# Transformer block: gated convolution, two mixture-of-experts layers, grouped head-pair attention

A Trainium2 kernel in raw Bass, and a series of changes to it. Each change is traced through the code, then its result is given.

The kernel keeps 512 tokens of width 1024 in `X` and sends them through a gated depthwise convolution with layer norm and `w_out`, a mixture-of-experts layer, attention over eight head pairs, and a second mixture-of-experts layer. SP issues the loads of weights and expert blocks, Pool gathers and scatters token rows, ACT evaluates activations and rounds operands to F32R leading parts, DVE forms trailing parts and updates, and PE runs the matmuls into eight PSUM banks. Most SBUF buffers are placed at fixed offsets, so later stages reuse the bytes of earlier ones. All ordering between engines comes from counted semaphores: producers increment with `then_inc`, consumers wait with `wait_ge`, and `Steps` does the same inside one engine. Expert blocks run in pairs, with the trip count `last` and the flag `two` for the last pair's second block loaded from routing results.

## The inputs

The reference program's inputs, by name, type and shape:

~~~text
x: float32 [1, 512, 1024]
a_norm: float32 [1, 1024]
a_w_in: float32 [1, 1024, 2048]
a_b_in: float32 [1, 2048]
a_w_dw: float32 [1, 31, 1024]
a_b_dw: float32 [1, 1024]
a_ln_g: float32 [1, 1024]
a_ln_b: float32 [1, 1024]
a_w_out: float32 [1, 1024, 1024]
a_b_out: float32 [1, 1024]
kv_norm: float32 [1024]
w_kv: float32 [1024, 6144]
b_norm: float32 [1, 1024]
b_w_q: float32 [1, 1024, 3072]
b_w_o: float32 [1, 1024, 1024]
ffn_norm: float32 [2, 1024]
router_group: float32 [2, 1024, 4]
router_expert: float32 [2, 4, 1024, 4]
w_gate: float32 [2, 16, 1024, 512]
w_up: float32 [2, 16, 1024, 512]
w_down: float32 [2, 16, 512, 1024]
final_norm: float32 [1024]
~~~

## The kernel

This version passes the check below. Parts that the changes do not touch are left out, as marked.

~~~python
from contextlib import ExitStack
import concourse.bass as bass
from concourse import mybir
ALU = mybir.AluOpType
ACT = mybir.ActivationFunctionType
AX = mybir.AxisListType.X
F32 = mybir.dt.float32
F32R = mybir.dt.float32r
BF16 = mybir.dt.bfloat16
U16 = mybir.dt.uint16
U32 = mybir.dt.uint32
I32 = mybir.dt.int32
P = 128
D = 1024
T = 512
NT = T // P
KT = D // P
CONV = 31
PAD = CONV - 1
HEAD = 64
NP_HEADS = D // HEAD // 2
NG = 3
E = 16
EG = 4
F = 512
FT = F // P
EPS = 1e-6
MAXC = T // P
XB = 8
SLOTS = E + XB
NOWHERE = 8 * T
BIG = 1e30
NU = 3
POOL_TAPS = 11
GLU_AT = 8
NPROD = 4
KV_ORDER = ([(1, 0), (1, 1), (1, 2), (0, 0), (1, 3), (0, 1)] + [(1, kt) for kt in range(4, KT)]
            + [(0, kt) for kt in range(2, KT)])
Q_READY = KV_ORDER.index((1, KT - 1)) + 1
V_NORM = {"a": 0, "f0": 8, "kv": 16, "q": 24, "f1": 32}
NORM_COLS = 40
PREV, OWN, PHASE, OWN_T, PREV_T, PHASE_T = range(6)
C_BIN, C_BDW, C_LNG, C_LNB, C_WDW = 0, 16, 24, 32, 40
CONV_COLS = C_WDW + KT * CONV
class Steps:
    def __init__(self, eng, sem):
        self.eng, self.sem, self.n, self.base = eng, sem, 0, 0
    def mark(self, ins):
        ins.then_inc(self.sem, 1)
        self.n += 1
    def wait(self, back=0):
        self.eng.wait_ge(self.sem, self.base + self.n - back)
    def step(self, ins):
        self.mark(ins)
        self.wait()
    def enter(self, i, per):
        self.base = i * per + 0
        self.saved, self.per = self.n, per
    def leave(self, trips):
        assert self.n - self.saved == self.per, (self.n - self.saved, self.per)
        self.base = 0
        self.n = self.saved + self.per * trips
class Count:
    def __init__(self, sem, keys, per):
        self.sem = sem
        self.before = {k: sum(per[:i]) for i, k in enumerate(keys)}
    def at(self, key, n):
        return self.before[key] + n
def build_program(nc, a):
    x, out = a["x"], a["out"]
    xn_dram = [nc.dram_tensor(f"xn_dram{l}", (T, D), F32).ap() for l in range(2)]
    y_dram = [nc.dram_tensor(f"y_dram{l}", (2 * T, D), F32).ap() for l in range(2)]
    with ExitStack() as ctx:
        def sb(name, shape, dt=F32):
            return ctx.enter_context(nc.sbuf_tensor(name, shape, dt))
        def sem(name):
            return ctx.enter_context(nc.semaphore(name))
        base = (nc.sbuf_base + 63) // 64 * 64
        def at(name, kib, shape, dt=F32):
            return nc.alloc_sbuf_tensor_at(name, shape, dt, offset=base + int(kib * 1024))
        X = at("X", 0, [P, NT, D])
        HT = at("HT", 16, [P, KT, T])
        HTQ = at("HTQ", 32, [P, KT, T])
        WR = at("WR", 48, [P, 6 * 4096])
        WO = at("WO", 144, [P, KT, D])
        SC = at("SC", 176, [P, 7680])
# ... lines 87 to 90 left out
        rstd = at("rstd", 207.53125, [P, NT])
        idle = at("idle", 207.5625, [P, 1])
        tick = at("tick", 207.59375, [P, 1])
        spare = at("spare", 207.625, [P, 16])
        wgh, wuh = at("wgh", 16, [P, KT, F], F32R), at("wuh", 144, [P, KT, F], F32R)
        wgl = [at(f"wgl{b}", 48 + 16 * b, [P, KT, F], F32R) for b in range(2)]
        wul = [at(f"wul{b}", 80 + 16 * b, [P, KT, F], F32R) for b in range(2)]
        xgh = [at(f"xgh{b}", 160 + 4 * b, [P, KT, P], F32R) for b in range(2)]
        xgl = [at(f"xgl{b}", 168 + 4 * b, [P, KT, P], F32R) for b in range(2)]
        HTh, HTl = at("HTh", 16, [P, KT, T], F32R), at("HTl", 32, [P, KT, T], F32R)
        HQh, HQl = at("HQh", 48, [P, KT, T], F32R), at("HQl", 64, [P, KT, T], F32R)
        wraw = at("wraw", 80, [P, NU, KT * P])
        wh, wl = at("wh", 92, [P, NU, KT * P], F32R), at("wl", 104, [P, NU, KT * P], F32R)
        oT = at("oT", 116, [P, KT, T])
        KQ = at("KQ", 132, [P, 4, NG, T])
        Vs = at("Vs", 156, [P, NG, NT, 2, P])
        rope_ab = at("rope_ab", 168, [P, 4, T])
        Pm2 = at("Pm", 176, [P, 3840])
        QKh = at("QKh", 176, [P, 2, NG, T], F32R)
# ... lines 110 to 112 left out
        NM = at("NM", 202.5, [P, 16])
        vT = at("vT", 203.5, [P, T])
        PS = [ctx.enter_context(nc.psum_tensor(f"PS{b}", [P, 512], F32)) for b in range(8)]
# ... lines 116 to 131 left out
        XN = {"a": cut(HTQf, 0, NT, D), "f0": cut(HTQf, 0, NT, D), "f1": cut(HTQf, 0, NT, D),
# ... lines 133 to 135 left out
        W_U = PAD + T
# ... lines 137 to 260 left out
        v_steps, p_steps = sem("v_steps"), sem("p_steps")
        win_in = [sem(f"win_in{b}") for b in range(2)]
        u_mm = [sem(f"u_mm{b}") for b in range(2)]
        sig_done = [sem(f"sig_done{b}") for b in range(2)]
        glu_done = [sem(f"glu_done{b}") for b in range(2)]
        pool_conv = [sem(f"pool_conv{b}") for b in range(2)]
        conv_done = [sem(f"conv_done{b}") for b in range(2)]
        bout_added, mean_mm, ln_d, ln_sq, var_mm = (sem(s) for s in ("bout_added", "mean_mm", "ln_d", "ln_sq", "var_mm"))
        lnvar_ready, lnstd_ready, ln_n, silu_done, wout_mm = (sem(s) for s in ("lnvar_ready", "lnstd_ready", "ln_n", "silu_done", "wout_mm"))
        conv_init, prod_done = sem("conv_init"), sem("prod_done")
        L2 = range(2)
        xn_stored = Count(sem("xn_stored"), L2, [NT * 16] * 2)
        rt_in = Count(sem("rt_in"), L2, [16] * 2)
        iota_done = Count(sem("iota_done"), L2, [4] * 2)
        src_ready = Count(sem("src_ready"), L2, [1] * 2)
        logit_mm = Count(sem("logit_mm"), L2, [1] * 2)
        gdiff = Count(sem("gdiff"), L2, [1] * 2)
        gexp_done = Count(sem("gexp_done"), L2, [2] * 2)
        both_ready = Count(sem("both_ready"), L2, [1] * 2)
# ... lines 280 to 314 left out
        def _(sp):
            for n in range(NT):
                sp.dma_start(X[:, n, :], x[0, n * P:(n + 1) * P, :]).then_inc(x_in[n], 16)
            for b in range(2):
                sp.dma_start(w_in_sb[b].rearrange("p a b c -> p (a b c)"), a["w_in"][b]).then_inc(win_in[b], 16)
            def expert_load(l, j, b, dst, name, s):
                src = a[name][bass.ds(j, 1), :, :].rearrange("e p n -> (e p) n") if not isinstance(j, int) else a[name][j]
                sp.dma_start(dst[b].rearrange("p a b -> p (a b)"), src).then_inc(s[l][b], 16)
            for c in range(2, KT):
                sp.wait_ge(u_mm[c % 2], c // 2)
                sp.dma_start(w_in_sb[c % 2].rearrange("p a b c -> p (a b c)"), a["w_in"][c]).then_inc(win_in[c % 2], 16)
                if c == 2:
                    expert_load(0, 1, 1, wg, "w_gate", wg_in)
                if c in (3, 4):
                    expert_load(0, c - 3, c - 3, wu, "w_up", wu_in)
                if c == 5:
                    expert_load(0, 0, 0, wd, "w_down", wd_in)
                if c == 6:
                    sp.dma_start(WO[:, :, :], a["w_out"]).then_inc(wout_in, 16)
            for b in range(2):
                sp.wait_ge(u_mm[b], KT // 2)
            expert_load(0, 0, 0, wg, "w_gate", wg_in)
            sp.wait_ge(bout_added, NT)
            expert_load(0, 1, 1, wd, "w_down", wd_in)
            def moe_sp(l):
                for n in range(NT):
                    sp.wait_ge(xn_ready.sem, xn_ready.at(f"f{l}", n + 1))
                    sp.dma_start(xn_dram[l][n * P:(n + 1) * P, :], XN[f"f{l}"][:, n, :]).then_inc(xn_stored.sem, 16)
                if l == 1:
                    for b in range(2):
                        expert_load(1, E + b, b, wg, "w_gate", wg_in)
                        expert_load(1, E + b, b, wu, "w_up", wu_in)
                    expert_load(1, E + 1, 1, wd, "w_down", wd_in)
                    expert_load(1, E, 0, wd, "w_down", wd_in)
                sp.wait_ge(routed.sem, routed.at(l, 1))
                last = sp.value_load(last_i[0:1, 0:1], min_val=E // 2 - 1, max_val=(E + XB) // 2 - 1)
                two = sp.value_load(two_i[0:1, 0:1], min_val=0, max_val=1)
                seconds = sp.value_load(two_i[0:1, 1:2], min_val=E // 2 * 16, max_val=(E + XB) // 2 * 16)
                before = sp.value_load(last_i[0:1, 1:2], min_val=E // 2 - 2, max_val=(E + XB) // 2 - 2)
                def expert_loads(i, bs, uses):
                    for b in bs:
                        j = sp.value_load(blk_e[0:1, bass.ds(2 * i + b, 1)], min_val=0, max_val=E - 1) + l * E
                        for dst, name, s, used in ((wg, "w_gate", wg_in, gate_mm), (wu, "w_up", wu_in, up_mm), (wd, "w_down", wd_in, down_mm)):
                            sp.wait_ge(used[l], uses + b)
                            expert_load(l, j, b, dst, name, s)
                with sp.Fori(1, last) as i:
                    expert_loads(i, (0, 1), 2 * i - 1)
                expert_loads(last, (0,), 2 * before + 1)
                with sp.If(two > 0):
                    expert_loads(last, (1,), 2 * before + 1)
                sp.wait_ge(y_stored[l][0], (last + 1) * 16)
                sp.wait_ge(y_stored[l][1], seconds)
                for n in range(NT):
                    for k in range(2):
                        sp.dma_start(yg[k][:, n, :], y_dram[l][k * T + n * P:k * T + (n + 1) * P, :]).then_inc(y_back[n], 16)
            moe_sp(0)
            def unit(src, s):
                sp.dma_start(wraw[:, s, :], src).then_inc(wu_raw[s], 16)
            for m in range(NU):
                unit(a["w_qkv"][m], m)
            sp.dma_start(rope_t[:, :, :], a["rope"]).then_inc(att_const, 16)
            sp.wait_ge(xT_ready.sem, xT_ready.at("kv", KT))
            sp.dma_start(masks[:, :, :].rearrange("p a b -> p (a b)"), a["masks"]).then_inc(att_const, 16)
            with sp.Fori(0, NP_HEADS - 1) as i:
# ... lines 379 to 394 left out
        def _(pool):
# ... lines 396 to 403 left out
            for n in range(NT):
                pool.wait_ge(xn_ready.sem, xn_ready.at("a", n + 1))
                nc.gpsimd.tensor_tensor(X[:, n, :], X[:, n, :], b_out_sb, ALU.add).then_inc(bout_added, 1)
            for c in range(POOL_TAPS - 2):
                steps.mark(nc.gpsimd.memset(accp[0][:, c:c + 1], 0.0))
# ... lines 409 to 424 left out
            def moe_pool(l):
# ... lines 426 to 436 left out
                def gather(b, n):
# ... lines 438 to 442 left out
                    pool.indirect_dma_start(xg[b], None, xn_dram[l], bass.IndirectOffsetOnAxis(ap=scol[b], axis=0),
                                            bounds_check=T - 1, oob_is_err=False).then_inc(gathered[l][b], 16)
                def scatter(b, n):
                    nc.gpsimd.tensor_copy(dcol[b], slot_ids[:, bass.ds(2 * n + b, 1)]).then_inc(dcol_done[l], 1)
# ... lines 447 to 449 left out
                    pool.indirect_dma_start(y_dram[l], bass.IndirectOffsetOnAxis(ap=dcol[b], axis=0), yst[b], None,
                                            bounds_check=2 * T - 1, oob_is_err=False).then_inc(y_stored[l][b], 16)
                pool.wait_ge(src_ready.sem, src_ready.at(l, 1))
                for b in range(2):
                    gather(b, 0)
                def stored(n):
                    for b in range(2):
                        pool.wait_ge(y_stored[l][b], n * 16)
                    nc.gpsimd.tensor_tensor(spare[:, 7:8], ident[:, 0:1], ident[:, 0:1], ALU.mult).then_inc(y_free[l], 1)
                def pair(i, more):
# ... lines 460 to 497 left out
        def _(act):
# ... lines 499 to 504 left out
            def norm_act(k):
                def square(n):
                    if k == "a":
                        act.wait_ge(x_in[n], 16)
                    else:
                        act.wait_ge(x_upd.sem, x_upd.at(k, n + 1))
                    nc.scalar.activation(XN[k][:, n, :], X[:, n, :], ACT.Square, accum_out=ss[:, n:n + 1]).then_inc(sq_done.sem, 1)
                square(0)
                for n in range(NT):
                    if n + 1 < NT:
                        square(n + 1)
                    act.wait_ge(var_ready.sem, var_ready.at(k, n + 1))
                    nc.scalar.activation(rstd[:, n:n + 1], ss[:, n:n + 1], ACT.Sqrt).then_inc(std_ready.sem, 1)
                if k == "out":
                    return
                if k == "kv":
                    for s in range(NU):
                        leading(s, 16, s, None)
                    for q, kt in KV_ORDER:
                        act.wait_ge(xT_ready.sem, xT_ready.at(k, kt + 1))
                        if not q:
                            act.wait_ge(ht_dve.sem, ht_dve.at(k, KV_ORDER.index((1, kt)) + 1))
                        dst, v = (HQh, V_NORM["q"]) if q else (HTh, V_NORM["kv"])
                        nc.scalar.activation(dst[:, kt, :], PS[kt][:, :], ACT.Copy, scale=vn[:, v + kt:v + kt + 1]).then_inc(ht_act.sem, 1)
                    return
                for kt in range(KT):
                    if kt % 2 == 0:
                        act.wait_ge(xT_ready.sem, xT_ready.at(k, kt + 1))
                        nc.scalar.activation(HT[:, kt, :], PS[kt][:, :], ACT.Copy, scale=vn[:, V_NORM[k] + kt:V_NORM[k] + kt + 1]).then_inc(ht_act.sem, 1)
            act.wait_ge(const_in, 48)
            for c, s in enumerate(y_done):
                nc.scalar.activation(spare[:, 4 + c:5 + c], ident[:, 0:1], ACT.Copy).then_inc(s, 1)
            norm_act("a")
            act.wait_ge(cvec_in, 16)
            def sigmoid(b, n):
                act.wait_ge(u_mm[b], n + 1)
                act.wait_ge(glu_done[b], n + 1)
                nc.scalar.activation(sig[b], PS[2 * b + 1][:, :], ACT.Sigmoid,
                                     bias=cv[:, bass.ds(2 * n + b + (C_BIN + KT), 1)]).then_inc(sig_done[b], 1)
            def products(b, i, ahead):
                act.wait_ge(glu_done[b], i + 2)
                for t in range(POOL_TAPS):
                    before = (POOL_TAPS - 1 - t) // NPROD * NPROD + t
                    if t >= NPROD:
                        act.wait_ge(p_steps, (2 * i + b + 1) * (POOL_TAPS - 2) + max(1, t - NPROD))
                    elif before == POOL_TAPS - 1:
                        act.wait_ge(pool_conv[1 - b], i + (b + 1))
                    else:
                        act.wait_ge(p_steps, (2 * i + b) * (POOL_TAPS - 2) + before)
                    tap = CONV - POOL_TAPS + t
                    nc.scalar.activation(ctap[t % NPROD], upad[b][:, tap:tap + T], ACT.Copy,
                                         scale=cv[:, bass.ds((2 * i + b) * CONV + (C_WDW + tap), 1)]).then_inc(prod_done, 1)
                    if ahead and t == 2:
                        sigmoid(*ahead)
            sigmoid(0, 0)
            with act.Fori(0, KT // 2 - 1) as i:
                products(0, i, (1, i))
                products(1, i, (0, i + 1))
            products(0, KT // 2 - 1, (1, KT // 2 - 1))
            products(1, KT // 2 - 1, None)
            for c in range(KT):
                act.wait_ge(ln_d, c + 1)
                if c >= 2:
                    act.wait_ge(var_mm, c - 1)
                nc.scalar.activation(lnsq[c % 2], HTQ[:, c, :], ACT.Square).then_inc(ln_sq, 1)
            act.wait_ge(lnvar_ready, 1)
            nc.scalar.activation(lnstd, lnstd, ACT.Sqrt).then_inc(lnstd_ready, 1)
            for c in range(KT):
                act.wait_ge(ln_n, c + 1)
                nc.scalar.activation(HTQ[:, c, :], HTQ[:, c, :], ACT.Silu, bias=cv[:, C_LNB + c:C_LNB + c + 1],
                                     scale=cv[:, C_LNG + c:C_LNG + c + 1]).then_inc(silu_done, 1)
            def moe_act(l):
                norm_act(f"f{l}")
                act.wait_ge(gdiff.sem, gdiff.at(l, 1))
                nc.scalar.activation(gexp, gexp, ACT.Exp).then_inc(gexp_done.sem, 1)
                nc.scalar.activation(pick, pick, ACT.Exp).then_inc(gexp_done.sem, 1)
                def lead(src, dst, w_in, done, n):
                    act.wait_ge(w_in, n * 16)
                    for q in range(2):
                        kts = slice(q * KT // 2, (q + 1) * KT // 2)
                        nc.scalar.activation(dst[:, kts, :], src[:, kts, :], ACT.Copy).then_inc(done, 1)
                def gate_lead(b, n, used):
                    if used is not None:
                        act.wait_ge(gate_mm[l], used)
                    lead(wg[b], wgh, wg_in[l][b], gh_done[l], n)
                def up_lead(b, n, used):
                    if used is not None:
                        act.wait_ge(up_mm[l], used)
                    lead(wu[b], wuh, wu_in[l][b], uh_done[l], n)
                def rows_lead(b, n):
                    act.wait_ge(xgT_done[l][b], n)
                    nc.scalar.activation(xgh[b][:, :, :], xgT[b], ACT.Copy).then_inc(xh_done[l], 1)
                gate_lead(0, 1, None)
                up_lead(0, 1, None)
                for b in range(2):
                    rows_lead(b, 1)
                act.wait_ge(routed.sem, routed.at(l, 1))
                two = act.value_load(two_i[0:1, 0:1], min_val=0, max_val=1)
                last = act.value_load(last_i[0:1, 0:1], min_val=E // 2 - 1, max_val=(E + XB) // 2 - 1)
                def pair(i, more):
                    def silu_gate(b):
                        act.wait_ge(gate_mm[l], 2 * i + (b + 1))
                        act.wait_ge(hid_done[l], 2 * i + (b + 1))
                        nc.scalar.activation(sil, PS[0][:, :], ACT.Silu).then_inc(sil_done[l], 1)
                    def store_y(b):
                        act.wait_ge(down_mm[l], 2 * i + (b + 1))
                        act.wait_ge(y_free[l], i + 1)
                        nc.scalar.activation(yst[b][:, 0:512], PS[3][:, :], ACT.Copy)
                        nc.scalar.activation(yst[b][:, 512:1024], PS[4][:, :], ACT.Copy).then_inc(y_done[l], 1)
                    silu_gate(0)
                    if more:
                        gate_lead(1, i + 1, 2 * i + 1)
                        up_lead(1, i + 1, 2 * i + 1)
                        silu_gate(1)
                        gate_lead(0, i + 2, 2 * i + 2)
                        rows_lead(0, i + 2)
                        up_lead(0, i + 2, 2 * i + 2)
                        store_y(0)
                        rows_lead(1, i + 2)
                        store_y(1)
                    else:
                        with act.If(two > 0):
                            gate_lead(1, i + 1, 2 * i + 1)
                            up_lead(1, i + 1, 2 * i + 1)
                            silu_gate(1)
                        store_y(0)
                        with act.If(two > 0):
                            store_y(1)
                with act.Fori(0, last) as i:
                    pair(i, True)
                pair(last, False)
            moe_act(0)
            def leading(s, n, m, used):
                act.wait_ge(wu_raw[s], n)
                if used is not None:
                    act.wait_ge(unit_mm, used)
                nc.scalar.activation(wh[:, s, :], wraw[:, s, :], ACT.Copy).then_inc(wh_done, 1)
            norm_act("kv")
            act.wait_ge(att_init, 1)
            with act.Fori(0, NP_HEADS) as i:
                def copy_leading(h):
# ... lines 646 to 652 left out
                    if h == 0:
                        act.wait_ge(rope_done, 12 * i + 10)
                        nc.scalar.activation(QKh[0:HEAD, 1, 0:2, :], Kh[h][0:HEAD, 0:2, :], ACT.Copy)
                        act.wait_ge(rope_done, 12 * i + 11)
                        nc.scalar.activation(QKh[0:HEAD, 1, 2, :], Kh[h][0:HEAD, 2, :], ACT.Copy).then_inc(hi_done, 1)
                    else:
                        nc.scalar.activation(QKh[0:HEAD, 1, :, :], Kh[h][0:HEAD, :, :], ACT.Copy).then_inc(hi_done, 1)
                for u in range(9):
                    g = u - 6
                    if g >= 0:
                        act.wait_ge(unit_mm, 9 * i + (u + 1))
                        if g > 0:
                            act.wait_ge(v_mm, 3 * i + g)
                        nc.scalar.activation(vT[:, :], PS[2 + g % 2][:, :], ACT.Copy).then_inc(vT_done, 1)
                    leading(u % NU, 48 * i + 16 * (u // NU + 2), u, 9 * i + (u + 1))
                    if u == 5:
# ... lines 669 to 671 left out
                    if g >= 0:
                        act.wait_ge(v_mm, 3 * i + (g + 1))
                        nc.scalar.activation(Vs[:, g, :, :, 0:HEAD], PS[2 + g % 2][:, :].rearrange("p (n h d) -> p n h d", n=NT, h=2),
                                             ACT.Copy).then_inc(v_done, 1)
                for h in range(2):
                    for k in range(4):
# ... lines 678 to 681 left out
            for c in range(KT):
                nc.scalar.activation(HQh[:, c, :], oT[:, c, :], ACT.Copy).then_inc(oTh_done, 1)
            for m in range(9 * NP_HEADS + NU, 9 * NP_HEADS + KT):
                leading(m % NU, 16 * (m // NU + 1), m, m - NU + 1)
# ... lines 686 to 688 left out
        def _(dve):
            steps = Steps(dve, v_steps)
            V = nc.vector
# ... lines 692 to 695 left out
            def norm_dve(k, update=None):
# ... lines 697 to 714 left out
                if k == "kv":
                    for s in range(NU):
                        trailing(s, s + 1)
                    for n, (q, kt) in enumerate(KV_ORDER):
                        dst, hi, v = (HQl, HQh, V_NORM["q"]) if q else (HTl, HTh, V_NORM["kv"])
                        dve.wait_ge(ht_act.sem, ht_act.at(k, n + 1))
                        V.scalar_tensor_tensor(dst[:, kt, :], PS[kt][:, :], vn[:, v + kt:v + kt + 1], hi[:, kt, :].bitcast(F32),
                                               ALU.mult, ALU.subtract).then_inc(ht_dve.sem, 1)
                else:
                    for kt in range(1, KT, 2):
                        dve.wait_ge(xT_ready.sem, xT_ready.at(k, kt + 1))
                        V.tensor_scalar(HT[:, kt, :], PS[kt][:, :], vn[:, V_NORM[k] + kt:V_NORM[k] + kt + 1], None, ALU.mult).then_inc(ht_dve.sem, 1)
            dve.wait_ge(const_in, 48)
            norm_dve("a")
# ... lines 729 to 732 left out
            def gated(b, n):
                dve.wait_ge(sig_done[b], n + 1)
                dve.wait_ge(pool_conv[b], n + 1)
                V.scalar_tensor_tensor(upad[b][:, PAD:PAD + T], PS[2 * b][:, :], cv[:, bass.ds(2 * n + b + C_BIN, 1)], sig[b],
                                       ALU.add, ALU.mult).then_inc(glu_done[b], 1)
            def taps(b, i, ahead):
# ... lines 739 to 749 left out
                dve.wait_ge(pool_conv[b], i + 2)
                V.tensor_tensor(HTQ[:, bass.ds(2 * i + b, 1), :].rearrange("p a b -> p (a b)"), accv[0], accp[b], ALU.add).then_inc(conv_done[b], 1)
            gated(0, 0)
            with dve.Fori(0, KT // 2 - 1) as i:
                steps.enter(i, per)
                taps(0, i, (1, i))
                taps(1, i, (0, i + 1))
                steps.leave(KT // 2 - 1)
            taps(0, KT // 2 - 1, (1, KT // 2 - 1))
            taps(1, KT // 2 - 1, None)
            dve.wait_ge(mean_mm, 1)
            for b in range(2):
                dve.wait_ge(conv_done[b], KT // 2 + 1)
            for c in range(KT):
                V.tensor_tensor(HTQ[:, c, :], HTQ[:, c, :], PS[4][:, :], ALU.subtract).then_inc(ln_d, 1)
            dve.wait_ge(var_mm, KT)
            V.tensor_scalar(lnstd, PS[5][:, :], EPS, None, ALU.add).then_inc(lnvar_ready, 1)
            dve.wait_ge(lnstd_ready, 1)
            steps.step(V.reciprocal(lnstd, lnstd))
            dve.wait_ge(ln_d, KT)
            for c in range(KT):
                V.tensor_tensor(HTQ[:, c, :], HTQ[:, c, :], lnstd, ALU.mult).then_inc(ln_n, 1)
            def projected(n, mm, k):
                for h in range(2):
                    dve.wait_ge(mm, 2 * n + h + 1)
                    ins = V.tensor_tensor(X[:, n, h * 512:(h + 1) * 512], X[:, n, h * 512:(h + 1) * 512], PS[2 * n + h][:, :], ALU.add)
                    steps.mark(ins) if h == 0 else ins.then_inc(x_upd.sem, 1)
                steps.wait()
                dve.wait_ge(x_upd.sem, x_upd.at(k, n + 1))
            def combined(n, l):
                dve.wait_ge(y_back[n], 32 * (l + 1))
                steps.step(V.scalar_tensor_tensor(X[:, n, :], yg[0][:, n, :], wt[0][:, n, :], X[:, n, :], ALU.mult, ALU.add))
                V.scalar_tensor_tensor(X[:, n, :], yg[1][:, n, :], wt[1][:, n, :], X[:, n, :], ALU.mult, ALU.add).then_inc(x_upd.sem, 1)
                dve.wait_ge(x_upd.sem, x_upd.at(("kv", "out")[l], n + 1))
            dve.wait_ge(bout_added, NT)
            norm_dve("f0", lambda n: projected(n, wout_mm, "f0"))
            def bc(ap, *shape):
                return ap.to_broadcast(list(shape))
            def first_max(values, top1, onehot, scratch):
                steps.step(V.tensor_reduce(top1, values, AX, ALU.max))
                steps.step(V.tensor_tensor(onehot, values, bc(top1, P, NT, EG), ALU.is_equal))
                steps.step(V.tensor_tensor(onehot, onehot, tie_w.rearrange("p (a b) -> p a b", a=1).to_broadcast([P, NT, EG]), ALU.mult))
                steps.step(V.tensor_reduce(scratch, onehot, AX, ALU.max))
                steps.step(V.tensor_tensor(onehot, onehot, bc(scratch, P, NT, EG), ALU.is_equal))
            def routing(l):
# ... lines 795 to 827 left out
                first_max(tmp4, top[1], esel[1], pick)
                V.tensor_tensor(pick, top[1], top[0], ALU.subtract).then_inc(gdiff.sem, 1)
                for k in range(2):
                    steps.mark(V.tensor_tensor(hot[k], gsel[:, :, :].rearrange("p n (g o) -> p n g o", o=1).to_broadcast([P, NT, EG, EG]),
# ... lines 832 to 839 left out
                def spread(ap, pat, *shape, **kw):
                    return ap.rearrange(pat, **kw).to_broadcast(list(shape))
# ... lines 842 to 872 left out
                steps.mark(V.tensor_copy(blk_e[:, 0:E], eidx))
                steps.mark(V.tensor_copy(blk_e[:, E:E + XB], blk_f))
                for q in range(4):
                    steps.mark(V.tensor_scalar(half4[:, q:q + 1], nover, float(2 * q), None, ALU.is_gt))
                    steps.mark(V.tensor_scalar(parity[:, q:q + 1], nover, float(2 * q), None, ALU.is_equal))
                steps.wait()
                steps.mark(V.tensor_reduce(gadd[:, 0:1], parity, AX, ALU.add))
                steps.step(V.tensor_reduce(nover, half4, AX, ALU.add))
                steps.mark(V.tensor_copy(two_i[:, 0:1], gadd[:, 0:1]))
                steps.step(V.tensor_tensor(gadd[:, 1:2], gadd[:, 0:1], nover, ALU.add))
                steps.mark(V.tensor_scalar(two_i[:, 1:2], gadd[:, 1:2], float(E // 2 - 1), 16.0, ALU.add, ALU.mult))
                steps.mark(V.tensor_scalar(last_i[:, 1:2], nover, float(E // 2 - 2), None, ALU.add))
                V.tensor_scalar(last_i[:, 0:1], nover, float(E // 2 - 1), None, ALU.add).then_inc(routed.sem, 1)
                dve.wait_ge(slots_mm.sem, slots_mm.at(l, 1))
                steps.step(V.tensor_copy(found, PS[2][:, 0:4 * SLOTS].rearrange("p (s c) -> p s c", s=4)))
                steps.mark(V.scalar_tensor_tensor(src_f, found[:, 1, :], float(P), found[:, 2, :], ALU.mult, ALU.add))
                steps.step(V.tensor_scalar(found[:, 0, :], found[:, 0, :], float(-NOWHERE), float(NOWHERE), ALU.mult, ALU.add))
                steps.step(V.tensor_tensor(src_f, src_f, found[:, 0, :], ALU.add))
                steps.mark(V.tensor_copy(src_ids, src_f))
                V.scalar_tensor_tensor(slot_ids, found[:, 3, :], float(T), src_f, ALU.mult, ALU.add).then_inc(src_ready.sem, 1)
                dve.wait_ge(gexp_done.sem, gexp_done.at(l, 2))
                steps.mark(V.tensor_reduce(gsum, gexp, AX, ALU.add))
# ... lines 895 to 898 left out
            def moe_dve(l):
# ... lines 900 to 902 left out
                gain = vn[:, V_NORM[f"f{l}"]:V_NORM[f"f{l}"] + KT]
                def trail(raw, hi, lo, lead_done, done, m):
                    for q in range(2):
                        kts = slice(q * KT // 2, (q + 1) * KT // 2)
                        dve.wait_ge(lead_done, 2 * m + (q + 1))
                        V.tensor_tensor(lo[:, kts, :], raw[:, kts, :], hi[:, kts, :].bitcast(F32), ALU.subtract).then_inc(done, 1)
                def gate_trail(b, m):
                    trail(wg[b], wgh, wgl[b], gh_done[l], gl_done[l], m)
                def up_trail(b, m):
                    trail(wu[b], wuh, wul[b], uh_done[l], ul_done[l], m)
                def copy_xgT(b, n):
                    dve.wait_ge(xgT_mm[l][b], n)
                    for q in range(2):
                        ins = V.tensor_tensor(xgT[b][:, 4 * q:4 * q + 4, :], PS[5 + q][:, :].rearrange("p (a b) -> p a b", a=4),
                                              gain[:, 4 * q:4 * q + 4].rearrange("p (a o) -> p a o", o=1).to_broadcast([P, 4, P]), ALU.mult)
                    ins.then_inc(xgT_done[l][b], 1)
                def rows_trail(b, m):
                    dve.wait_ge(xh_done[l], m + 1)
                    V.tensor_tensor(xgl[b][:, :, :], xgT[b], xgh[b][:, :, :].bitcast(F32), ALU.subtract).then_inc(xl_done[l], 1)
                gate_trail(0, 0)
                for b in range(2):
# ... lines 924 to 928 left out
                    def hidden(b):
                        dve.wait_ge(sil_done[l], 2 * i + (b + 1))
                        dve.wait_ge(up_mm[l], 2 * i + (b + 1))
                        V.tensor_tensor(hid, PS[1][:, :], sil, ALU.mult).then_inc(hid_done[l], 1)
                    def copy_hidT(b):
                        dve.wait_ge(hT_mm[l], 2 * i + (b + 1))
                        if b == 1:
                            dve.wait_ge(down_mm[l], 2 * i + 1)
                        V.tensor_copy(hidT.rearrange("p a b -> p (a b)"), PS[2][:, :]).then_inc(hidT_done[l], 1)
# ... lines 938 to 965 left out
            def trailing(s, m):
                dve.wait_ge(wh_done, m)
                V.tensor_tensor(wl[:, s, :], wraw[:, s, :], wh[:, s, :].bitcast(F32), ALU.subtract).then_inc(wl_done, 1)
            norm_dve("kv", lambda n: combined(n, 0))
            dve.wait_ge(att_const, 32)
            per = 2 * 5 + 2 * 1 + 2 * 1
            with dve.Fori(0, NP_HEADS) as i:
# ... lines 973 to 1011 left out
                for h in range(2):
                    O = PS[3 - h]
# ... lines 1014 to 1020 left out
            for c in range(KT):
                dve.wait_ge(oTh_done, c + 1)
                V.tensor_tensor(HQl[:, c, :], oT[:, c, :], HQh[:, c, :].bitcast(F32), ALU.subtract).then_inc(oTl_done, 1)
            for m in range(9 * NP_HEADS + NU, 9 * NP_HEADS + KT):
                trailing(m % NU, m + 1)
# ... lines 1026 to 1029 left out
        def _(pe):
            M = nc.tensor
            def norm_pe(k):
                if k in ("f0", "f1"):
                    pe.wait_ge(x_upd.sem, x_upd.at(k, NT))
                for n in range(NT):
                    pe.wait_ge(xn_ready.sem, xn_ready.at(k, n + 1))
                    for kt in range(KT):
                        ins = M.transpose(PS[kt][:, n * P:(n + 1) * P], XN[k][:, n, kt::KT], ident[:, :])
                        if n == NT - 1:
                            ins.then_inc(xT_ready.sem, 1)
            def normed(k):
                n = Q_READY if k == "kv" else KT // 2
                pe.wait_ge(ht_act.sem, ht_act.at(k, n))
                pe.wait_ge(ht_dve.sem, ht_dve.at(k, n))
            pe.wait_ge(const_in, 48)
            norm_pe("a")
            normed("a")
            with pe.Fori(0, KT // 2) as i:
                for b in range(2):
                    pe.wait_ge(win_in[b], (i + 1) * 16)
                    pe.wait_ge(glu_done[b], i + 1)
# ... lines 1052 to 1054 left out
                    ins.then_inc(u_mm[b], 1)
            pe.wait_ge(conv_init, 1)
            for c in range(KT):
                pe.wait_ge(conv_done[c % 2], c // 2 + 2)
                ins = M.matmul(PS[4][:, :], onesf, HTQ[:, c, :], start=c == 0, stop=c == KT - 1)
            ins.then_inc(mean_mm, 1)
            for c in range(KT):
                pe.wait_ge(ln_sq, c + 1)
                M.matmul(PS[5][:, :], onesf, lnsq[c % 2], start=c == 0, stop=c == KT - 1).then_inc(var_mm, 1)
            pe.wait_ge(wout_in, 16)
            pe.wait_ge(lnvar_ready, 1)
            for c in range(KT):
                pe.wait_ge(silu_done, c + 1)
                for n in range(NT):
                    for h in range(2):
                        ins = M.matmul(PS[2 * n + h][:, :], HTQ[:, c, n * P:(n + 1) * P], WO[:, c, h * 512:(h + 1) * 512],
                                       start=c == 0, stop=c == KT - 1)
                        if c == KT - 1:
                            ins.then_inc(wout_mm, 1)
            def moe_pe(l):
                norm_pe(f"f{l}")
                normed(f"f{l}")
                pe.wait_ge(rt_in.sem, rt_in.at(l, 16))
                for n in range(NT):
                    for kt in range(KT):
                        ins = M.matmul(PS[0][:, n * (EG + E):(n + 1) * (EG + E)], HT[:, kt, n * P:(n + 1) * P], rt[:, kt, :],
# ... lines 1081 to 1096 left out
                def transpose_rows(b, n):
                    pe.wait_ge(gathered[l][b], n * 16)
                    if b == 1 or not isinstance(n, int):
                        pe.wait_ge(xgT_done[l][1 - b], n - 1 if b == 0 else n)
                    for kt in range(KT):
                        ins = M.transpose(PS[5 + kt // 4][:, (kt % 4) * P:(kt % 4 + 1) * P], xg[b][:, kt::KT], ident[:, :])
                    ins.then_inc(xgT_mm[l][b], 1)
                for b in range(2):
                    transpose_rows(b, 1)
                def project(dst, b, m, hi, lo, ready):
                    pe.wait_ge(xl_done[l], m + 1)
                    for kt in range(KT):
# ... lines 1109 to 1114 left out
                def pair(i, more):
                    def gate(b):
                        if b == 1:
                            pe.wait_ge(sil_done[l], 2 * i + 1)
                        project(PS[0][:, :], b, 2 * i + b, wgh, wgl[b], gl_done[l]).then_inc(gate_mm[l], 1)
                    def up(b):
                        project(PS[1][:, :], b, 2 * i + b, wuh, wul[b], ul_done[l]).then_inc(up_mm[l], 1)
                    def transpose_hidden(b):
                        pe.wait_ge(hid_done[l], 2 * i + (b + 2))
                        for ft in range(FT):
                            ins = M.transpose(PS[2][:, ft * P:(ft + 1) * P], hid[:, ft::FT], ident[:, :])
                        ins.then_inc(hT_mm[l], 1)
                    def down(b):
                        pe.wait_ge(wd_in[l][b], (i + 1) * 16)
                        pe.wait_ge(hidT_done[l], 2 * i + (b + 1))
                        pe.wait_ge(y_done[l], 2 * i + (b + 1))
                        for h in range(2):
                            for ft in range(FT):
                                ins = M.matmul(PS[3 + h][:, :], hidT[:, ft, :], wd[b][:, ft, h * 512:(h + 1) * 512],
                                               start=ft == 0, stop=ft == FT - 1)
                        ins.then_inc(down_mm[l], 1)
                    gate(0)
                    up(0)
                    if more:
                        gate(1)
                        transpose_hidden(0)
                        transpose_rows(0, i + 2)
                        up(1)
                        down(0)
                        transpose_hidden(1)
                        transpose_rows(1, i + 2)
                        down(1)
                    else:
                        with pe.If(two > 0):
                            gate(1)
                        transpose_hidden(0)
                        with pe.If(two > 0):
                            up(1)
                        down(0)
                        with pe.If(two > 0):
                            transpose_hidden(1)
                            down(1)
                with pe.Fori(0, last) as i:
                    pair(i, True)
                pair(last, False)
            moe_pe(0)
            norm_pe("kv")
            normed("kv")
            pe.wait_ge(att_const, 32)
            pe.wait_ge(att_init, 1)
            with pe.Fori(0, NP_HEADS) as i:
                def tile_of(g, n):
                    return slice(n * P, (n + 1) * P) if g == 0 else slice(n, T, NT)
                for t in range(6):
                    hi, lo, g = (HQh, HQl, t) if t < 3 else (HTh, HTl, t - 3)
                    if t == 3:
                        pe.wait_ge(ht_act.sem, ht_act.at("kv", 2 * KT))
                        pe.wait_ge(ht_dve.sem, ht_dve.at("kv", 2 * KT))
                    pe.wait_ge(wl_done, 9 * i + (t + 1))
                    if t < 2:
                        pe.wait_ge(row_done, 2 * i + 1)
                    else:
                        pe.wait_ge(rope_ab_done, 6 * i + (t - 1))
                    for kt in range(KT):
                        whk, wlk = wh[:, t % NU, kt * P:(kt + 1) * P], wl[:, t % NU, kt * P:(kt + 1) * P]
                        M.matmul(PS[t % 2][:, :], whk, hi[:, kt, :], start=kt == 0, stop=False)
                        M.matmul(PS[t % 2][:, :], whk, lo[:, kt, :], start=False, stop=False)
                        ins = M.matmul(PS[t % 2][:, :], wlk, hi[:, kt, :], start=False, stop=kt == KT - 1)
# ... lines 1183 to 1196 left out
                def turn(g):
                    pe.wait_ge(vT_done, 3 * i + (g + 1))
                    for n in range(NT):
                        ins = M.transpose(PS[2 + g % 2][:, n * P:(n + 1) * P], vT[:, tile_of(g, n)], ident[:, :])
                    ins.then_inc(v_mm, 1)
# ... lines 1202 to 1252 left out
                def weigh(h):
                    pe.wait_ge(v_done, 3 * i + 3)
                    O = PS[3 - h]
# ... lines 1256 to 1298 left out
def bf16_bits(x):
    import numpy as np
    return (np.ascontiguousarray(x, np.float32).view(np.uint32) >> 16).astype(np.uint16)
def constants():
# ... lines 1303 to 1314 left out
    cos = np.tile(np.cos(ang), (4, 1)).astype(np.float32)
    sin = np.tile(np.sin(ang), (4, 1)).astype(np.float32)
# ... lines 1317 to 1344 left out
def kernel(**inputs):
# ... lines 1346 to 1349 left out
    aps = {n: nc.dram_tensor(n, v.shape, mybir.dt.from_np(v.dtype), kind="ExternalInput").ap() for n, v in arrays.items()}
    aps["w_out"] = aps["w_out"].rearrange("c p n -> p c n")
    aps["out"] = nc.dram_tensor("out", (1, T, D), F32, kind="ExternalOutput").ap()
# ... lines 1353 to 1356 left out
~~~

## The check

Each version is built for the chip and then run in the instruction-level simulator with its race detector on. The run must end, and the outputs must be finite and agree with the reference within bounds. A version can fail by a data race (a PSUM bank conflict among them), a semaphore race, a deadlock, NaN or inf, wrong values, a read of memory that it has not written, or a refusal by the build. The simulator fills memory that was never written with NaN and refuses most reads of bytes that still belong to an earlier tile.

## Change 1, to the kernel above

~~~diff
--- before.py
+++ after.py
@@ -97,6 +97,7 @@
         wul = [at(f"wul{b}", 80 + 16 * b, [P, KT, F], F32R) for b in range(2)]
         xgh = [at(f"xgh{b}", 160 + 4 * b, [P, KT, P], F32R) for b in range(2)]
         xgl = [at(f"xgl{b}", 168 + 4 * b, [P, KT, P], F32R) for b in range(2)]
+        WOh, WOl = at("WOh", 112, [P, KT, D], F32R), at("WOl", 144, [P, KT, D], F32R)
         HTh, HTl = at("HTh", 16, [P, KT, T], F32R), at("HTl", 32, [P, KT, T], F32R)
         HQh, HQl = at("HQh", 48, [P, KT, T], F32R), at("HQl", 64, [P, KT, T], F32R)
         wraw = at("wraw", 80, [P, NU, KT * P])
@@ -267,6 +268,7 @@
         conv_done = [sem(f"conv_done{b}") for b in range(2)]
         bout_added, mean_mm, ln_d, ln_sq, var_mm = (sem(s) for s in ("bout_added", "mean_mm", "ln_d", "ln_sq", "var_mm"))
         lnvar_ready, lnstd_ready, ln_n, silu_done, wout_mm = (sem(s) for s in ("lnvar_ready", "lnstd_ready", "ln_n", "silu_done", "wout_mm"))
+        wo_lead, silu_lead, silu_trail = sem("wo_lead"), sem("silu_lead"), sem("silu_trail")
         conv_init, prod_done = sem("conv_init"), sem("prod_done")
         L2 = range(2)
         xn_stored = Count(sem("xn_stored"), L2, [NT * 16] * 2)
@@ -327,19 +329,19 @@
                     expert_load(0, 1, 1, wg, "w_gate", wg_in)
                 if c in (3, 4):
                     expert_load(0, c - 3, c - 3, wu, "w_up", wu_in)
-                if c == 5:
-                    expert_load(0, 0, 0, wd, "w_down", wd_in)
                 if c == 6:
                     sp.dma_start(WO[:, :, :], a["w_out"]).then_inc(wout_in, 16)
             for b in range(2):
                 sp.wait_ge(u_mm[b], KT // 2)
             expert_load(0, 0, 0, wg, "w_gate", wg_in)
-            sp.wait_ge(bout_added, NT)
-            expert_load(0, 1, 1, wd, "w_down", wd_in)
             def moe_sp(l):
                 for n in range(NT):
                     sp.wait_ge(xn_ready.sem, xn_ready.at(f"f{l}", n + 1))
                     sp.dma_start(xn_dram[l][n * P:(n + 1) * P, :], XN[f"f{l}"][:, n, :]).then_inc(xn_stored.sem, 16)
+                if l == 0:
+                    sp.wait_ge(wout_mm, 2 * NT)
+                    for b in range(2):
+                        expert_load(0, b, b, wd, "w_down", wd_in)
                 if l == 1:
                     for b in range(2):
                         expert_load(1, E + b, b, wg, "w_gate", wg_in)
@@ -562,6 +564,10 @@
                 products(1, i, (0, i + 1))
             products(0, KT // 2 - 1, (1, KT // 2 - 1))
             products(1, KT // 2 - 1, None)
+            act.wait_ge(wout_in, 16)
+            act.wait_ge(bout_added, NT)
+            for c in range(KT):
+                nc.scalar.activation(WOh[:, c, :], WO[:, c, :], ACT.Copy).then_inc(wo_lead, 1)
             for c in range(KT):
                 act.wait_ge(ln_d, c + 1)
                 if c >= 2:
@@ -573,6 +579,8 @@
                 act.wait_ge(ln_n, c + 1)
                 nc.scalar.activation(HTQ[:, c, :], HTQ[:, c, :], ACT.Silu, bias=cv[:, C_LNB + c:C_LNB + c + 1],
                                      scale=cv[:, C_LNG + c:C_LNG + c + 1]).then_inc(silu_done, 1)
+                act.wait_ge(silu_done, c + 1)
+                nc.scalar.activation(HTh[:, c, :], HTQ[:, c, :], ACT.Copy).then_inc(silu_lead, 1)
             def moe_act(l):
                 norm_act(f"f{l}")
                 act.wait_ge(gdiff.sem, gdiff.at(l, 1))
@@ -762,6 +770,11 @@
                 dve.wait_ge(conv_done[b], KT // 2 + 1)
             for c in range(KT):
                 V.tensor_tensor(HTQ[:, c, :], HTQ[:, c, :], PS[4][:, :], ALU.subtract).then_inc(ln_d, 1)
+            def wo_trail(c):
+                dve.wait_ge(wo_lead, c + 1)
+                steps.mark(V.tensor_tensor(WOl[:, c, :], WO[:, c, :], WOh[:, c, :].bitcast(F32), ALU.subtract))
+            for c in range(5):
+                wo_trail(c)
             dve.wait_ge(var_mm, KT)
             V.tensor_scalar(lnstd, PS[5][:, :], EPS, None, ALU.add).then_inc(lnvar_ready, 1)
             dve.wait_ge(lnstd_ready, 1)
~~~

ACT now writes rounded copies `WOh` and `HTh`, DVE writes five chunks of `WOl`, and the first `w_down` loads move behind `wout_mm`, while PE's projection code stays as it was. Two things are to be checked: whether PE's matmuls still find `w_out` in `WO`, whose offset `WOl` shares, and whether the bytes of `WOh` hold no other live data from its first write on.

`WO` and `WOl` both start at 144 KiB with eight chunks of 4 KiB, so chunk c of one is chunk c of the other. For c = 0 to 4, `wo_trail(c)` waits for ACT's `wo_lead` and writes the difference over chunk c. Each write is marked, so `steps.step(V.reciprocal(lnstd, lnstd))` waits for all five. Only then does DVE increment `ln_n`, which ACT's Silu needs before `silu_done` reaches 1.

PE's projection waits for `silu_done` and then, at c = 0, reads `WO[:, c, h * 512:(h + 1) * 512]`. Those bytes now belong to `WOl`, and the simulator refuses the read. A chip would not refuse it; chunks 0 to 4 would be multiplied by rounding residuals, so the values would be wrong there too.

`WOh` covers 112 to 144 KiB, the top of `WR`. Its first write follows `wout_in` and `bout_added`, and the first `w_down` loads now wait for `wout_mm` to reach 8, which only PE's last projection chunk gives. The refused read at chunk 0 comes before the first of those eight increments.

Verdict: it reads memory that it has not written, or goes out of bounds.

Result: the version read memory that it had not written, or went out of bounds.

~~~text
RuntimeError: Attempt to read data for sbuf tensor WO_53 (id: 10) accessed memory that's potentially conflicting with
  - WOl_74 (line 80, 
~~~

## Change 2, to the kernel above

~~~diff
--- before.py
+++ after.py
@@ -97,6 +97,7 @@
         wul = [at(f"wul{b}", 80 + 16 * b, [P, KT, F], F32R) for b in range(2)]
         xgh = [at(f"xgh{b}", 160 + 4 * b, [P, KT, P], F32R) for b in range(2)]
         xgl = [at(f"xgl{b}", 168 + 4 * b, [P, KT, P], F32R) for b in range(2)]
+        WOh, WOl = at("WOh", 112, [P, KT, D], F32R), at("WOl", 144, [P, KT, D], F32R)
         HTh, HTl = at("HTh", 16, [P, KT, T], F32R), at("HTl", 32, [P, KT, T], F32R)
         HQh, HQl = at("HQh", 48, [P, KT, T], F32R), at("HQl", 64, [P, KT, T], F32R)
         wraw = at("wraw", 80, [P, NU, KT * P])
@@ -267,6 +268,7 @@
         conv_done = [sem(f"conv_done{b}") for b in range(2)]
         bout_added, mean_mm, ln_d, ln_sq, var_mm = (sem(s) for s in ("bout_added", "mean_mm", "ln_d", "ln_sq", "var_mm"))
         lnvar_ready, lnstd_ready, ln_n, silu_done, wout_mm = (sem(s) for s in ("lnvar_ready", "lnstd_ready", "ln_n", "silu_done", "wout_mm"))
+        wo_lead, silu_lead, silu_trail = sem("wo_lead"), sem("silu_lead"), sem("silu_trail")
         conv_init, prod_done = sem("conv_init"), sem("prod_done")
         L2 = range(2)
         xn_stored = Count(sem("xn_stored"), L2, [NT * 16] * 2)
@@ -327,19 +329,19 @@
                     expert_load(0, 1, 1, wg, "w_gate", wg_in)
                 if c in (3, 4):
                     expert_load(0, c - 3, c - 3, wu, "w_up", wu_in)
-                if c == 5:
-                    expert_load(0, 0, 0, wd, "w_down", wd_in)
                 if c == 6:
                     sp.dma_start(WO[:, :, :], a["w_out"]).then_inc(wout_in, 16)
             for b in range(2):
                 sp.wait_ge(u_mm[b], KT // 2)
             expert_load(0, 0, 0, wg, "w_gate", wg_in)
-            sp.wait_ge(bout_added, NT)
-            expert_load(0, 1, 1, wd, "w_down", wd_in)
             def moe_sp(l):
                 for n in range(NT):
                     sp.wait_ge(xn_ready.sem, xn_ready.at(f"f{l}", n + 1))
                     sp.dma_start(xn_dram[l][n * P:(n + 1) * P, :], XN[f"f{l}"][:, n, :]).then_inc(xn_stored.sem, 16)
+                if l == 0:
+                    sp.wait_ge(wout_mm, 2 * NT)
+                    for b in range(2):
+                        expert_load(0, b, b, wd, "w_down", wd_in)
                 if l == 1:
                     for b in range(2):
                         expert_load(1, E + b, b, wg, "w_gate", wg_in)
@@ -562,6 +564,10 @@
                 products(1, i, (0, i + 1))
             products(0, KT // 2 - 1, (1, KT // 2 - 1))
             products(1, KT // 2 - 1, None)
+            act.wait_ge(wout_in, 16)
+            act.wait_ge(bout_added, NT)
+            for c in range(KT):
+                nc.scalar.activation(WOh[:, c, :], WO[:, c, :], ACT.Copy).then_inc(wo_lead, 1)
             for c in range(KT):
                 act.wait_ge(ln_d, c + 1)
                 if c >= 2:
@@ -573,6 +579,8 @@
                 act.wait_ge(ln_n, c + 1)
                 nc.scalar.activation(HTQ[:, c, :], HTQ[:, c, :], ACT.Silu, bias=cv[:, C_LNB + c:C_LNB + c + 1],
                                      scale=cv[:, C_LNG + c:C_LNG + c + 1]).then_inc(silu_done, 1)
+                act.wait_ge(silu_done, c + 1)
+                nc.scalar.activation(HTh[:, c, :], HTQ[:, c, :], ACT.Copy).then_inc(silu_lead, 1)
             def moe_act(l):
                 norm_act(f"f{l}")
                 act.wait_ge(gdiff.sem, gdiff.at(l, 1))
@@ -762,13 +770,24 @@
                 dve.wait_ge(conv_done[b], KT // 2 + 1)
             for c in range(KT):
                 V.tensor_tensor(HTQ[:, c, :], HTQ[:, c, :], PS[4][:, :], ALU.subtract).then_inc(ln_d, 1)
+            def wo_trail(c):
+                dve.wait_ge(wo_lead, c + 1)
+                steps.mark(V.tensor_tensor(WOl[:, c, :], WO[:, c, :], WOh[:, c, :].bitcast(F32), ALU.subtract))
+            for c in range(5):
+                wo_trail(c)
             dve.wait_ge(var_mm, KT)
             V.tensor_scalar(lnstd, PS[5][:, :], EPS, None, ALU.add).then_inc(lnvar_ready, 1)
             dve.wait_ge(lnstd_ready, 1)
             steps.step(V.reciprocal(lnstd, lnstd))
             dve.wait_ge(ln_d, KT)
-            for c in range(KT):
-                V.tensor_tensor(HTQ[:, c, :], HTQ[:, c, :], lnstd, ALU.mult).then_inc(ln_n, 1)
+            for c in range(KT + 2):
+                if c < KT:
+                    V.tensor_tensor(HTQ[:, c, :], HTQ[:, c, :], lnstd, ALU.mult).then_inc(ln_n, 1)
+                if c >= 2:
+                    if c - 2 >= 5:
+                        wo_trail(c - 2)
+                    dve.wait_ge(silu_lead, c - 1)
+                    V.tensor_tensor(HTl[:, c - 2, :], HTQ[:, c - 2, :], HTh[:, c - 2, :].bitcast(F32), ALU.subtract).then_inc(silu_trail, 1)
             def projected(n, mm, k):
                 for h in range(2):
                     dve.wait_ge(mm, 2 * n + h + 1)
@@ -1061,14 +1080,16 @@
             for c in range(KT):
                 pe.wait_ge(ln_sq, c + 1)
                 M.matmul(PS[5][:, :], onesf, lnsq[c % 2], start=c == 0, stop=c == KT - 1).then_inc(var_mm, 1)
-            pe.wait_ge(wout_in, 16)
             pe.wait_ge(lnvar_ready, 1)
             for c in range(KT):
-                pe.wait_ge(silu_done, c + 1)
+                pe.wait_ge(silu_trail, c + 1)
                 for n in range(NT):
+                    hi, lo = HTh[:, c, n * P:(n + 1) * P], HTl[:, c, n * P:(n + 1) * P]
                     for h in range(2):
-                        ins = M.matmul(PS[2 * n + h][:, :], HTQ[:, c, n * P:(n + 1) * P], WO[:, c, h * 512:(h + 1) * 512],
-                                       start=c == 0, stop=c == KT - 1)
+                        dst, cols = PS[2 * n + h][:, :], slice(h * 512, (h + 1) * 512)
+                        M.matmul(dst, hi, WOh[:, c, cols], start=c == 0, stop=False)
+                        M.matmul(dst, hi, WOl[:, c, cols], start=False, stop=False)
+                        ins = M.matmul(dst, lo, WOh[:, c, cols], start=False, stop=c == KT - 1)
                         if c == KT - 1:
                             ins.then_inc(wout_mm, 1)
             def moe_pe(l):
~~~

The output projection is split into leading and trailing F32R parts, with three matmuls per product, and the first `w_down` loads move behind `wout_mm`. Two things are to be checked: whether PE's wait on `silu_trail` also orders each `WOl` chunk before its matmuls, and whether writing `HTl` over `HTQ` and `WOl` over `WO` happens only after every read of the old chunk.

PE waits for `silu_trail` to reach c + 1 before chunk c. DVE issues `wo_trail` for chunks 0 to 4 ahead of `steps.step(V.reciprocal(lnstd, lnstd))`, whose wait counts their marks. Chunks 5 to 7 are issued directly ahead of the `HTl` write of the same chunk, and the Trainium skill, under "PSUM — Partial Sum Buffer", calls VectorE's queue strict FIFO; `copy_xgT` in the passing kernel rests on the same order, as only its second write increments `xgT_done` and ACT then reads both. DVE has also waited for `wo_lead` and `silu_lead`, so that one count covers `WOl`, `WOh`, `HTh` and `HTl`.

`HTl` and `HTQ` both start at 32 KiB, `WOl` and `WO` at 144 KiB, chunk on chunk, and each subtraction works in place. Mean and variance reads of `HTQ` end before DVE passes `mean_mm` and `var_mm`; ACT's Silu and copy end before `silu_lead` reaches the chunk's count. ACT's read of a `WO` chunk ends before its `wo_lead`. PE's projection now reads neither old buffer.

No circle forms: ACT issues all eight `wo_lead` increments before its first `ln_d` wait, and at pass c DVE needs `silu_lead` c - 1, which rests on an `ln_n` issued two passes earlier. The `w_down` loads wait for all eight `wout_mm` increments, so `WOh` is no longer read when they start.

Verdict: it passes the check.

Result: the version passed the check.

## Change 3, to the kernel above

~~~diff
--- before.py
+++ after.py
@@ -349,7 +349,7 @@
                 sp.wait_ge(routed.sem, routed.at(l, 1))
                 last = sp.value_load(last_i[0:1, 0:1], min_val=E // 2 - 1, max_val=(E + XB) // 2 - 1)
                 two = sp.value_load(two_i[0:1, 0:1], min_val=0, max_val=1)
-                seconds = sp.value_load(two_i[0:1, 1:2], min_val=E // 2 * 16, max_val=(E + XB) // 2 * 16)
+                seconds = sp.value_load(two_i[0:1, 1:2], min_val=E // 2, max_val=(E + XB) // 2)
                 before = sp.value_load(last_i[0:1, 1:2], min_val=E // 2 - 2, max_val=(E + XB) // 2 - 2)
                 def expert_loads(i, bs, uses):
                     for b in bs:
@@ -363,7 +363,7 @@
                 with sp.If(two > 0):
                     expert_loads(last, (1,), 2 * before + 1)
                 sp.wait_ge(y_stored[l][0], (last + 1) * 16)
-                sp.wait_ge(y_stored[l][1], seconds)
+                sp.wait_ge(y_stored[l][1], seconds * 16)
                 for n in range(NT):
                     for k in range(2):
                         sp.dma_start(yg[k][:, n, :], y_dram[l][k * T + n * P:k * T + (n + 1) * P, :]).then_inc(y_back[n], 16)
@@ -879,8 +879,7 @@
                 steps.mark(V.tensor_reduce(gadd[:, 0:1], parity, AX, ALU.add))
                 steps.step(V.tensor_reduce(nover, half4, AX, ALU.add))
                 steps.mark(V.tensor_copy(two_i[:, 0:1], gadd[:, 0:1]))
-                steps.step(V.tensor_tensor(gadd[:, 1:2], gadd[:, 0:1], nover, ALU.add))
-                steps.mark(V.tensor_scalar(two_i[:, 1:2], gadd[:, 1:2], float(E // 2 - 1), 16.0, ALU.add, ALU.mult))
+                steps.mark(V.scalar_tensor_tensor(two_i[:, 1:2], gadd[:, 0:1], float(E // 2 - 1), nover, ALU.add, ALU.add))
                 steps.mark(V.tensor_scalar(last_i[:, 1:2], nover, float(E // 2 - 2), None, ALU.add))
                 V.tensor_scalar(last_i[:, 0:1], nover, float(E // 2 - 1), None, ALU.add).then_inc(routed.sem, 1)
                 dve.wait_ge(slots_mm.sem, slots_mm.at(l, 1))
~~~

DVE now stores the unscaled count of second-block stores in `two_i` with one `scalar_tensor_tensor`, and SP multiplies the loaded value by 16 in its wait. Two things are to be checked: whether `seconds * 16` equals the final count of `y_stored[l][1]` and is accepted as a wait value, and whether the fused instruction reads finished `gadd` and `nover` and gives the same sum.

`last_i[:, 0:1]` holds `nover` + 7, and `two_i[:, 1:2]` now holds `gadd[:, 0:1]` + 7 + `nover`, which is `last` + `two`. Pairs 0 to `last` - 1 each store a second block, and the last pair does so only under `two > 0`. Each scatter adds 16, so `seconds * 16` is the final count, the same number that was stored scaled before.

The loaded value fits its bounds of 8 and 12. An overflow count of 0 sets the q = 0 parity, giving 0 + 1 + 7; a positive one makes the reduced `nover` 1 to 4. SP already accepts a register product as a wait value in `sp.wait_ge(y_stored[l][0], (last + 1) * 16)`.

`steps.step(V.tensor_reduce(nover, half4, AX, ALU.add))` waits for a count that includes the marked `gadd[:, 0:1]` reduction, so both inputs are finished. The operand order, as in the `src_f` line, gives (`gadd` + 7) + `nover`, small integers exact in fp32. SP loads the result after `routed`, which a later instruction in VectorE's strict FIFO queue increments.

Verdict: it passes the check.

Result: the version passed the check.
